# A change to a kernel

A Trainium2 kernel in Tile. Each change is traced through the code before it is run; then its result is given, and at the end why.

## The inputs

From the reference program:

~~~python
D_MODEL = 1024
BATCH = 1
SEQ = 512
DEPTH = 2
N_A_LAYERS = DEPTH // 2
N_B_LAYERS = DEPTH - N_A_LAYERS
MEM_LEN = 256
MEM_HEADS = 4
MEM_HEAD_DIM = 64
MEM_W = MEM_HEADS * MEM_HEAD_DIM
MIX_W = D_MODEL
MAIN_W = MIX_W - MEM_W
GLA_HEADS = 4
GLA_DV = MAIN_W // GLA_HEADS
GLA_DK = GLA_DV // 2
GLA_RANK = 16
GLA_GATE_NORM = 16.0
GLA_CHUNK = 16
NSA_HEADS = 12
NSA_GROUPS = 4
NSA_HEAD_DIM = MAIN_W // NSA_HEADS
NSA_REP = NSA_HEADS // NSA_GROUPS
CMP_BLOCK = 32
CMP_STRIDE = 16
CMP_HIDDEN = 128
SEL_BLOCK = 64
SEL_TOPK = 16
WINDOW = 512
Q_BLOCK = 64
REL_BUCKETS = 32
REL_MAX_DIST = 128
FFN_DIM = 2816
CONV_WIDTH = 3
EPS = 1e-6
GLA_SIZES = (GLA_HEADS * GLA_DK, GLA_HEADS * GLA_DK, GLA_HEADS * GLA_DV, GLA_HEADS * GLA_DV, GLA_RANK, MEM_W)
GLA_IN = sum(GLA_SIZES)
NSA_SIZES = (NSA_HEADS * NSA_HEAD_DIM, NSA_HEADS * 3, MEM_W)
NSA_IN = sum(NSA_SIZES)
SHARED_KV_W = 6 * NSA_GROUPS * NSA_HEAD_DIM
kernel_name = 'hybrid_gla_nsa_yoco_trunk'
~~~

The reference program's inputs, by name, type and shape:

~~~text
x: float32 [1, 512, 1024]
mem: float32 [1, 256, 1024]
norm_mix: float32 [2, 1024]
norm_mem: float32 [2, 1024]
w_mem_kv: float32 [2, 1024, 512]
w_out: float32 [2, 1024, 1024]
norm_ffn: float32 [2, 1024]
w_up: float32 [2, 1024, 5632]
conv_w: float32 [2, 3, 5632]
conv_b: float32 [2, 5632]
w_down: float32 [2, 2816, 1024]
gla_w_in: float32 [1, 1024, 2576]
gla_w_gate_up: float32 [1, 16, 384]
gla_b_gate: float32 [1, 384]
gla_out_norm: float32 [1, 192]
nsa_w_in: float32 [1, 1024, 1060]
kv_norm: float32 [1024]
w_kv_shared: float32 [1024, 1536]
cmp_pos: float32 [2, 32, 64]
cmp_w1: float32 [2, 2048, 128]
cmp_b1: float32 [2, 128]
cmp_w2: float32 [2, 128, 64]
cmp_b2: float32 [2, 64]
rel_bias: float32 [32, 12]
final_norm: float32 [1024]
~~~

## The kernel

This version passes the check below. Parts that the changes do not touch are left out, as marked.

~~~python
import math
from contextlib import ExitStack
import numpy as np
import concourse.bacc as bacc
import concourse.bass as bass
import concourse.tile as tile
from concourse import mybir
from concourse.bass_utils import run_bass_kernel_spmd
from concourse.masks import make_identity
F32 = mybir.dt.float32
FR = mybir.dt.float32r
AF = mybir.ActivationFunctionType
ALU = mybir.AluOpType
AX = mybir.AxisListType
S = 512
D = 1024
KC = 8
MEM = 256
# ... lines 19 to 75 left out
        tiles = 6 if l else 8
# ... lines 77 to 155 left out
class Trunk:
    def __init__(self, nc, tc, ctx, I, out, W):
        self.nc, self.tc, self.I, self.out, self.W = nc, tc, I, out, W
        P = lambda name, bufs, **kw: ctx.enter_context(tc.tile_pool(name=name, bufs=bufs, **kw))
# ... lines 160 to 162 left out
        self.wraw = P("wraw", 3)
        self.wsp = P("wsp", 3)
        self.tmp = P("tmp", 1)
        self.small = P("small", 4)
        self.psum = P("psum", 1, space=bass.MemoryType.PSUM)
        self.dram = P("dram", 1, space=bass.MemoryType.DRAM)
        self.n = 0
    def t(self, pool, shape, tag, dt=F32, bufs=None):
        self.n += 1
        kw = {} if bufs is None else {"bufs": bufs}
        name = f"{tag}_{self.n}"
        n = math.prod(shape[1:])
        if pool in (self.psum, self.dram, self.small) or n % 64 == 0:
            return pool.tile(shape, dt, tag=tag, name=name, **kw)
        flat = pool.tile([shape[0], (n + 63) // 64 * 64], dt, tag=tag, name=name, **kw)[:, :n]
        dims = "abcd"[:len(shape) - 1]
        return flat.rearrange(f"p ({' '.join(dims)}) -> p {' '.join(dims)}", **dict(zip(dims, shape[1:])))
    def ps(self, tag):
        return self.t(self.psum, [128, 512], tag, bufs={"acc": 2, "sc": 2, "pt": 2, "po": 2}[tag])
    def setup(self):
        nc, I = self.nc, self.I
# ... lines 184 to 234 left out
        wh = self.t(self.wsp, [128, 1024], "wh", FR)[:, :cols]
# ... lines 236 to 270 left out
        wh, wl = w
# ... lines 272 to 275 left out
        at = dict(at)
# ... lines 277 to 325 left out
    def rms_rows(self, N, tag, after=None, pb=None):
# ... lines 327 to 349 left out
    def stack_q(self, qf, pool, qpool, direct=False):
        out = []
        for hh in range(2):
            out.append([self.t(pool, [128, S], f"Q{c}{hh}", FR, bufs=1) for c in "hl"])
            if direct:
                a = slice(64 * hh, 64 * hh + 64)
                for r in (hh, 1 - hh):
                    self.nc.scalar.activation(out[hh][0][64 * r:64 * r + 64], qf[a], AF.Copy)
                    self.nc.vector.tensor_tensor(out=out[hh][1][64 * r:64 * r + 64], in0=qf[a], in1=out[hh][0][a].bitcast(F32), op=ALU.subtract)
                continue
            qd = self.t(qpool, [128, S], "qd", bufs=2)
            self.dup(qd, qf, 64 * hh)
            self.split_to(out[hh][0], out[hh][1], qd)
        return out
    def project_q(self, w, rb, pool, bufs=1, tag="qf"):
        ps = self.ps("acc")
        self.projA(ps, w)
        qf = self.t(pool, [128, S], tag, bufs=bufs)
        self.evacuated = self.nc.vector.scalar_tensor_tensor(out=qf, in0=ps, scalar=-0.125, in1=rb, op0=ALU.mult, op1=ALU.mult)
        return qf
    def mem_kv(self, l, keep, banks="acc"):
        nc, I = self.nc, self.I
        mK = []
        with self.tc.tile_pool(name=f"memp{l}", bufs=2, side="right") as pool:
# ... lines 374 to 403 left out
            values = self.stepsB(f"memv{l}", 0, 4, MEM, pv, mx)
            for _ in range(6):
                next(values)
# ... lines 407 to 417 left out
            for _ in values:
# ... lines 419 to 422 left out
    def mem_att(self, qfs, pool, mK, mV, mo, first, fill, qpool, direct=False):
        nc = self.nc
        Q, P, PT = {}, {}, {}
# ... lines 426 to 443 left out
        def turn(m, qt, between=None):
            ts = slice(128 * qt, 128 * qt + 128)
            if qt == 0:
                PT[m] = [self.t(pool, [128, 2, S], f"mPT{hh}", bufs=1) for hh in range(2)]
            for hh in range(2):
# ... lines 449 to 452 left out
                ins = eng(PT[m][hh][:, :, ts], pt[:, :256].rearrange("p (k t) -> p k t", k=2))
                if between and hh == 0:
                    between(ins)
        def out(m):
            po = self.ps("pt")
            for kt in range(2):
                for hh in range(2):
                    g = 2 * m + hh
                    nc.tensor.matmul(po[64 * hh:64 * hh + 64, :], mV[:, kt, 64 * g:64 * g + 64], PT[m][hh][:, kt, :], start=kt == 0, stop=kt == 1)
# ... lines 462 to 478 left out
    def gla_layer(self):
        nc, I, tc = self.nc, self.I, self.tc
        with ExitStack() as outer:
# ... lines 482 to 488 left out
            with tc.tile_pool(name="glap", bufs=1) as pp:
                qps = [self.ps(tag) for tag in ("acc", "acc", "sc")]
# ... lines 491 to 532 left out
                def queries_keys(i, after=None, steps=()):
                    j, r = divmod(i, 2)
                    qp = qps[i] if i < 3 else self.ps("acc")
                    if i > 1:
                        yield from self.stepsA(qp, self.wget(self.W[("glak", "glaq")[r]][j]), at=steps)
                    sc = DK ** -0.5 if r else 1.0
                    for lo, hi, dst in ((0, DK, qk[:, :, r, j, :]), (DK, 128, qk[32 * j:32 * j + 32, :, r, 3, :])):
                        ins = nc.vector.scalar_tensor_tensor(out=dst, in0=qp[lo:hi].rearrange("p (c t) -> p c t", c=4), scalar=sc,
# ... lines 541 to 631 left out
                with tc.tile_pool(name="memk0", bufs=1, side="right") as mk:
                    mK, mV = self.mem_kv(0, mk, "sc")
                    with tc.tile_pool(name="mema0", bufs=1, side="right") as mp:
# ... lines 635 to 641 left out
                        def values():
                            pv = [self.ps("acc" if t < 2 else "po") for t in range(4)]
                            yield from self.stepsB("glav", 0, 2, 512, pv, self.x)
                            for t in range(4):
                                nc.scalar.activation(v[:, t, :512], pv[t], AF.Copy, scale=rc[:, t:t + 1])
                            for i in (4, 5):
                                yield from queries_keys(i)
                        vs = values()
# ... lines 650 to 659 left out
            with tc.tile_pool(name="glac", bufs=2) as cp:
                mask = self.t(cp, [128, 64, 7], "mask", bufs=1)
                nc.scalar.dma_start(mask, I["c_mask"].rearrange("p (a b) -> p a b", b=7))
                St = [self.t(cp, [DK, DV], f"S{h}", bufs=1) for h in range(4)]
                Cs = [self.t(cp, [128, 128], f"C{i}", bufs=1) for i in range(3)]
# ... lines 665 to 667 left out
                sgT = [self.t(cp, [128, S], f"sg{f}", bufs=1) for f in range(6)]
                main = [None] * 6 + mo
                def gates():
                    for f in range(6):
                        wh, wl = self.wget(self.W["glag"][f])
                        ps = self.ps("acc")
# ... lines 674 to 680 left out
                        u = self.t(cp, [128, S], "u", bufs=1)
# ... lines 682 to 725 left out
                def front(c, h, E, x1, tot):
# ... lines 727 to 736 left out
                    am = self.t(cp, [128, 64, 7], "am")
# ... lines 738 to 746 left out
                def both_backs(c, p, E, x1, tot, Cs_, ss):
# ... lines 748 to 751 left out
                    if c < 3:
                        for po, h in zip(pos, hs):
                            nc.tensor.transpose(po[:, 384:384 + DK], E[:, 7, h, :], self.ident[:DK, :DK])
                        for po in pos:
                            kTs.append(self.t(cp, [128, DK], "kT"))
# ... lines 757 to 761 left out
                    for i, h in enumerate(hs):
# ... lines 763 to 770 left out
                        jk = self.t(cp, [128, DV], "jk", bufs=1)
# ... lines 772 to 780 left out
                    out_ps[m] = self.ps("acc" if m < 2 else "sc")
# ... lines 782 to 803 left out
                decayed = lambda: (self.t(cp, [DK, 8, 4, 128], "E"), self.t(cp, [DK, 4, 64], "x1"), self.t(self.small, [DK, 4, 3], "tot"))
# ... lines 805 to 810 left out
                for c in range(4):
                    more = c < 3
                    if c:
                        backs(c - 1, 1, fr, before)
# ... lines 815 to 843 left out
                    before, now = now, new
                backs(3, 1, fr, before)
# ... lines 846 to 877 left out
                    banks[n] = self.ps("acc" if n - first < 2 else "sc")
# ... lines 879 to 881 left out
                banks[m] = self.ps("acc")
# ... lines 883 to 922 left out
                plain.append((self.wget(self.W[f"up{l}"][n]), self.ps("acc")))
# ... lines 924 to 1222 left out
                ps = self.ps("acc")
# ... lines 1224 to 1278 left out
            ps = self.ps("acc")
# ... lines 1280 to 1297 left out
        at = {5: norm, 6: lambda: turn(0, 1), 8: lambda: turn(1, 1), 10: lambda: turn(2, 1), 11: put, 18: lambda: turn(3, 0), 20: lambda: turn(3, 1)}
# ... lines 1299 to 1324 left out
        nc, I = self.nc, self.I
# ... lines 1326 to 1347 left out
    def nsa_layer(self):
        nc, I, tc = self.nc, self.I, self.tc
        with ExitStack() as outer:
# ... lines 1351 to 1360 left out
            with tc.tile_pool(name="nsap", bufs=2) as pp:
# ... lines 1362 to 1365 left out
                        pk.append(self.ps("acc"))
# ... lines 1367 to 1388 left out
                ps = self.ps("acc")
# ... lines 1390 to 1408 left out
                            ps = self.ps("acc")
# ... lines 1410 to 1427 left out
                        t0 = self.t(pp, [128, 4, S], "T0", bufs=1).rearrange("p g t -> p (g t)")
                        w1 = [t0[:, 1024 * c:1024 * c + 1024] for c in range(2)]
                        for c in range(2):
                            nc.sync.dma_start(w1[c], I["wp"][self.W["cmpw11"][c]])
                    else:
                        w1 = [self.wload(self.W["cmpw10"][c]) for c in range(2)]
                    TP = []
                    for i in range(2):
                        tp = self.t(pp, [128, 8, 128], f"tp{i}", bufs=1)
                        pos = self.vec[:, V_POS + 16 * j + 8 * i:V_POS + 16 * j + 8 * i + 8]
                        ins = nc.vector.tensor_tensor(out=tp, in0=T[j].rearrange("p g (w k r) -> p k (g w) r", k=8, r=2)[:, :, :, 0],
                                                in1=pos.unsqueeze(2).to_broadcast([128, 8, 128]), op=ALU.add)
                        if j:
                            self.behind(ins, hidden)
                        TP.append(tp.rearrange("p k (g w) -> p k g w", g=4))
                    fill(12)
                    ph = self.ps("sc")
                    for p in range(16):
                        wb = w1[p // 8][:, 128 * (p % 8):128 * (p % 8) + 128]
                        nc.tensor.matmul(ph[:, :124], wb, TP[p // 8][:, p % 8, :, p // 8:p // 8 + 31], start=p == 0, stop=p == 15)
                        if p % 4 == 3:
                            fill(6)
                    hb = self.t(self.small, [128, 1], "hb")
                    b1 = self.vec[:, V_CMPB1 + j:V_CMPB1 + j + 1]
                    self.behind(nc.vector.tensor_scalar_mul(hb, b1, 0.5), self.left)
                    th = self.t(pp, [128, 4, 31], "cth", bufs=1)
                    phv = ph[:, :124].rearrange("p (g w) -> p g w", g=4)
                    nc.scalar.activation(th, phv, AF.Tanh, scale=0.5, bias=hb)
                    hu = self.t(pp, [128, 4, 31], "chu", bufs=1)
                    nc.vector.tensor_scalar_add(hu, phv, b1)
                    hid = self.t(pp, [128, 4, 32], "hid", bufs=1)
                    nc.vector.memset(hid, 0.0)
                    hidden = nc.vector.scalar_tensor_tensor(out=hid[:, :, :31], in0=th, scalar=1.0, in1=hu, op0=ALU.add, op1=ALU.mult)
                    fill(12)
                    ps = self.ps("pt")
                    if j == 0:
                        nc.tensor.matmul(ps[:, :128], cw2[:, :128], hid, start=True, stop=True)
                        for hh in range(2):
                            r = slice(64 * hh, 64 * hh + 64)
                            nc.vector.tensor_scalar(kcT[r, :, hh], ps[r, 64 * hh:64 * hh + 64].rearrange("p (g w) -> p g w", g=2), 0.5,
                                                    self.vec[r, V_CMPB2:V_CMPB2 + 1], op0=ALU.mult, op1=ALU.add)
                    else:
                        for g in range(4):
                            r = slice(32 * (g // 2), 32 * (g // 2) + 32)
                            nc.tensor.matmul(ps[r, 64 * (g % 2):64 * (g % 2) + 64], hid[:, g, :], cw2[:, 128:192], start=True, stop=True)
                        vcf = [self.t(pp, [64, 128], f"vcf{g}", bufs=1) for g in range(2)]
                        for g in range(2):
                            nc.gpsimd.memset(vcf[g], 0.0)
                            nc.gpsimd.memset(vcz[g][64:, 1].bitcast(F32), 0.0)
                        for g in range(4):
                            hh = g // 2
                            r = slice(32 * hh, 32 * hh + 31)
                            nc.vector.scalar_tensor_tensor(out=vcf[g % 2][r, 64 * hh:64 * hh + 64], in0=ps[r, 64 * (g % 2):64 * (g % 2) + 64], scalar=0.5,
                                                           in1=b2[r, :], op0=ALU.mult, op1=ALU.add)
                        for g in range(2):
                            for r in (0, 64):
                                nc.scalar.activation(vcz[g][r:r + 64, 0], vcf[g], AF.Copy)
                            nc.vector.tensor_tensor(out=vcz[g][:64, 1], in0=vcf[g], in1=vcz[g][:64, 0].bitcast(F32), op=ALU.subtract)
                for _ in ks:
                    pass
            qp = outer.enter_context(tc.tile_pool(name="nsaq", bufs=1))
            qfs_, Qs, strips, pos, Ps, PTs, scaled = {}, {}, {}, {}, {}, {}, []
            spans = {(0, 3): (slice(0, 256), slice(256, 1280)), (1, 2): (slice(0, 512), slice(512, 1280))}
            by_branch = lambda flat: flat.rearrange("p (b k) -> p b k", b=2)
            steps = [(a, qts) for a in range(6) for qts in ((0, 3), (1, 2))]
            last = []
            def pe(ins):
                if last:
                    tc.add_manual_dep(ins.ins, last[0].ins.name, mybir.DependencyInfo(mybir.DependencyClass.NoSync, mybir.DependencyReason.DATA),
                                      reason="order")
                last[:] = [ins]
            mm = lambda *args, **kw: pe(nc.tensor.matmul(*args, **kw))
            tr = lambda *args: pe(nc.tensor.transpose(*args))
            def project(a):
                wh, wl = self.wget(self.W["nsaq"][a], GMIX)
                ps = self.ps("acc")
                for k in range(KC):
                    ws = slice(128 * k, 128 * k + 128)
                    xh, xl = self.x[k]
                    for i, (u, w) in enumerate(((wh, xh), (wl, xh), (wh, xl))):
                        mm(ps, u[:, ws], w, start=k + i == 0, stop=k == KC - 1 and i == 2)
                        if k < KC - 1 or i < 2:
                            yield
                qfs_[a] = self.t(qp, [128, S], "qf", bufs=1)
                nc.vector.scalar_tensor_tensor(out=qfs_[a], in0=ps, scalar=-0.125, in1=rb, op0=ALU.mult, op1=ALU.mult)
                yield
            def queries(a):
                qd = []
                for hh in range(2):
                    qd.append(self.t(qp, [128, S], "qd", bufs=2))
                    self.dup(qd[hh], qfs_[a], 64 * hh)
                strips[a], Qs[a] = [], []
                def strip(hh):
                    st = self.t(qp, [128, 896], "strip", bufs=3)
                    src = self.vecd[a + 6 * hh, :]
                    strips[a].append(st)
                    return nc.sync.dma_start(st, bass.AP(tensor=src.tensor, offset=src.offset + 1, ap=[[1, 128], [1, 896]]))
                def parts(hh):
                    Qs[a].append([self.t(qp, [128, S], f"Q{c}{hh}", FR, bufs=1) for c in "hl"])
                    self.split_to(Qs[a][hh][0], Qs[a][hh][1], qd[hh])
                if a == 0:
                    yield
                    for hh in range(2):
                        self.behind(strip(hh), self.copied)
                    yield
                    parts(0)
                    parts(1)
                    yield
                for hh in range(2 if a else 0):
                    strip(hh)
                    yield
                    parts(hh)
                    yield
            def scores(s):
                a, qts = steps[s]
                for hh in range(2):
                    g = (a + 6 * hh) // 3
                    Q, st = Qs[a][hh], strips[a][hh]
                    f = self.t(self.small, [128, 2, 2], "ssm", bufs=6)
                    flat = self.t(wp, [128, 1280], "P", bufs=3)
                    for j, qt in enumerate(qts):
                        n = 128 * (qt + 1)
                        ts = slice(128 * qt, 128 * qt + 128)
                        P = by_branch(flat[:, spans[qts][j]])
                        bias = bass.AP(tensor=st.tensor, offset=st.offset + 383 + n, ap=[st.ap[0], [-1, n]])
                        mn = self.t(self.small, [128, 2], "smn", bufs=6)
                        for brs in ((0, 1),) if qt < 2 else ((0,), (1,)):
                            sc = self.ps("po" if brs == (1,) else "sc")
                            for i in range(2):
                                mm(sc[:, :n * len(brs)], Q[i][:, ts], K[g][:, brs[0]:brs[-1] + 1, :n], start=i == 0, stop=i == 1)
                            for br in brs:
                                nc.vector.tensor_tensor_reduce(out=P[:, br, :n], in0=sc[:, n * (br - brs[0]):n * (br - brs[0]) + n], in1=bias, scale=1.0, scalar=3e38,
                                                               op0=ALU.add, op1=ALU.min, accum_out=mn[:, br:br + 1])
                                nc.scalar.activation(P[:, br, :n], P[:, br, :n], AF.Exp, scale=-1.0, bias=mn[:, br:br + 1], accum_out=f[:, j, br:br + 1])
                            if qt == qts[1] and brs[-1]:
                                nc.vector.reciprocal(f, f)
                                gt = bass.AP(tensor=gates.tensor, offset=gates.offset + 36 * qts[0] + 18 * hh + 3 * a + 1,
                                             ap=[gates.ap[0], [36 * (qts[1] - qts[0]), 2], [1, 2]])
                                nc.gpsimd.tensor_tensor(out=f, in0=f, in1=gt, op=ALU.mult)
                                for i, t in enumerate(qts):
                                    P = by_branch(flat[:, spans[qts][i]])
                                    for bs in (slice(0, 2),) if t < 2 else (slice(0, 1), slice(1, 2)):
                                        w = bs.stop - bs.start
                                        nc.gpsimd.tensor_tensor(out=P[:, bs], in0=P[:, bs], in1=f[:, i, bs].unsqueeze(2).to_broadcast([128, w, 128 * t + 128]),
                                                                op=ALU.mult)
                                scaled.append((s, hh, flat))
                            yield
            def compressed(a):
                qf = qfs_[a]
                pc = self.ps("sc")
                for n in range(4):
                    self.halves(pc[:, 64 * n:64 * n + 64], qf[:, 128 * (3 - n):128 * (4 - n)], kcT[:, a // 3], mm)
                Pc = self.t(wp, [128, 4, 2, 32], "Pc", bufs=1)
                nc.gpsimd.memset(Pc[:, :, :, 31:32], 1e-30)
                for hh in range(2):
                    st = strips[a][hh]
                    bias = bass.AP(tensor=st.tensor, offset=st.offset + 864, ap=[st.ap[0], [-128, 4], [-16, 31]])
                    nc.vector.tensor_tensor(out=Pc[:, :, hh, 0:31], in0=pc[:, :256].rearrange("p (n b k) -> p n b k", n=4, b=2)[:, :, hh, 0:31], in1=bias, op=ALU.add)
                Pv = Pc.rearrange("p n b k -> p (n b) k")
                mn = self.t(self.small, [128, 8], "cmn")
                nc.vector.tensor_reduce(out=mn, in_=Pv[:, :, 0:31], op=ALU.min, axis=AX.X)
                nc.vector.tensor_tensor(out=Pv[:, :, 0:31], in0=Pv[:, :, 0:31], in1=mn.unsqueeze(2).to_broadcast([128, 8, 31]), op=ALU.subtract)
                nc.scalar.activation(Pv[:, :, 0:31], Pv[:, :, 0:31], AF.Exp, scale=-1.0)
                yield
                nc.gpsimd.tensor_tensor(out=Pv[:, 6:8, :], in0=Pv[:, 6:8, :], in1=cmask.unsqueeze(1).to_broadcast([128, 2, 32]), op=ALU.mult)
                f = self.t(self.small, [128, 8], "cf")
                nc.vector.tensor_reduce(out=f, in_=Pv, op=ALU.add, axis=AX.X)
                nc.vector.reciprocal(f, f)
                g = bass.AP(tensor=gates.tensor, offset=gates.offset + 108 + 3 * a, ap=[gates.ap[0], [-36, 4], [18, 2]])
                nc.gpsimd.tensor_tensor(out=f.rearrange("p (n b) -> p n b", n=4), in0=f.rearrange("p (n b) -> p n b", n=4), in1=g, op=ALU.mult)
                nc.gpsimd.tensor_tensor(out=Pv, in0=Pv, in1=f.unsqueeze(2).to_broadcast([128, 8, 32]), op=ALU.mult)
                yield
                self.split_to(X[:, :, 0], X[:, :, 1], Pc.rearrange("p n b k -> p n (b k)"))
                yield
                pt = self.ps("pt")
                for n in range(4):
                    tr(pt[:, 128 * (3 - n):128 * (4 - n)].bitcast(FR), X[:, n].rearrange("p a b -> p (a b)"), self.identr)
                nc.scalar.activation(PcT, pt, AF.Copy)
                yield
            run = lambda g, n=1: [next(g, None) for _ in range(n)]
            with ExitStack() as ms:
                mk = ms.enter_context(tc.tile_pool(name="memk1", bufs=1, side="right"))
                mK, mV = self.mem_kv(1, mk)
                wp = outer.enter_context(tc.tile_pool(name="nsaw", bufs=1))
                mp = ms.enter_context(tc.tile_pool(name="mema1", bufs=1, side="right"))
                qfs = [self.project_q(self.wget(self.W["nsamq"][m], GMIX), rb, self.tmp, bufs=2, tag="sq") for m in range(2)]
                def values():
                    pv = [self.ps("acc" if t < 2 else "po") for t in range(4)]
                    yield from self.stepsB("nsav", 0, 2, 512, pv, self.x, GKV)
                    for t in range(4):
                        nc.scalar.activation(V[:, t], pv[t].rearrange("p (a d) -> p a d", d=64), AF.Copy, scale=rc[:, t:t + 1])
                def others():
                    gen = project(0)
                    for _ in range(8):
                        yield run(gen, 3)
                    q = queries(0)
                    for i, _ in enumerate(values()):
                        if i == 16:
                            run(q, 2)
                        if i == 24:
                            run(q)
                        yield
                    gen, first = project(1), scores(0)
                    run(c)
                    for i in range(8):
                        if i in (0, 1, 2, 4, 5, 6):
                            run(first)
                        if i == 3:
                            run(c)
                        yield run(gen, 3)
                c = compressed(0)
                vs = others()
                upto = lambda n: lambda: run(vs, n)
                self.mem_att(qfs, mp, mK, mV, mo, upto(8), upto(4), qp)
                for _ in vs:
                    pass
            main = [None] * 6 + mo
            with tc.tile_pool(name="nsac", bufs=2) as cp:
                o = [self.t(self.tmp, [128, S], tag, bufs=n) for tag, n in (("sqacc", 1), ("sq", 2), ("sq", 2))]
                PcT = self.t(cp, [128, S], "PcT", FR, bufs=1)
                X = self.t(cp, [128, 4, 2, 64], "Pcs", FR, bufs=1)
                turned = {}
                def copies():
                    while scaled:
                        s, hh, flat = scaled.pop(0)
                        a, qts = steps[s]
                        direct = s == 11 and hh == 1
                        R = flat if direct else self.t(cp, [128, 1280], "R", FR, bufs=3)
                        for sp, t in zip(spans[qts], qts):
                            n = sp.stop - sp.start
                            for lo in () if direct else (0,) if t < 2 else (0, n // 2):
                                c = slice(sp.start + lo, sp.start + lo + (n if t < 2 else n // 2))
                                nc.sync.dma_start(R[:, c].bitcast(F32), flat[:, c])
                            Ps[a, t, hh] = by_branch(R[:, sp]), F32 if direct else FR
# ... lines 1662 to 1668 stand in the diff
                            PT = PTs[a, qt, hh] = by_branch(flat[:, sp])
                            for brs in ((0, 1),) if qt < 2 else ((0,), (1,)):
                                pt = self.ps("pt" if brs != (1,) else "acc" if s < 8 else "sc" if s == 11 else "pt")
                                for j, br in enumerate(brs):
                                    for kt in range(qt + 1):
                                        tr(pt[:, n * j + 128 * kt:n * j + 128 * kt + 128].bitcast(dt), P[:, br, 128 * kt:128 * kt + 128],
                                           self.identr.bitcast(dt))
                                eng = nc.vector.tensor_copy if qt == 1 or qt == 3 and brs[0] else nc.scalar.copy
                                copied = eng(PT[:, brs[0]:brs[-1] + 1, :], pt[:, :n * len(brs)].rearrange("p (b k) -> p b k", b=len(brs)))
                                turned[eng == nc.scalar.copy] = copied
                                yield
                def values(s):
                    a, qts = steps[s]
                    if qts[0] == 0:
                        pos[a] = self.ps("po")
                        for i in range(2):
                            mm(pos[a], vcz[a // 3][:, i], PcT, start=i == 0, stop=False, skip_group_check=True)
                    po = pos[a]
                    for qt in qts:
                        ts = slice(128 * qt, 128 * qt + 128)
                        T = [PTs.pop((a, qt, hh)) for hh in range(2)]
                        for br in range(2):
                            for kt in range(qt + 1):
                                for hh in range(2):
                                    g = (a + 6 * hh) // 3
                                    mm(po[64 * hh:64 * hh + 64, ts], V[:, kt, 4 * br + g, :], T[hh][:, br, 128 * kt:128 * kt + 128],
                                       start=False, stop=br == 1 and kt == qt, skip_group_check=True)
                        if qt == 2:
                            if a < 3:
                                nc.scalar.copy(o[a], po)
                            else:
                                main[a] = self.split(po, self.xp, [128, S], "x")
                    yield
                def turns():
                    for s in range(12):
                        yield from weights_t(s)
                copies()
                now = turns()
# ... lines 1707 to 1728 stand in the diff
                        run(ahead)
                        if s or i > 1:
# ... lines 1731 to 1737 stand in the diff
                        self.behind(self.made, turned[True])
                        self.behind(self.left, turned[False])
                run(now, 2)
                run(values(11))
            self.w_out(1, main)
    def build(self):
        nc = self.nc
        self.x = [None] * KC
        self.setup()
        self.gla_layer()
        self.ffn(0, False)
# ... lines 1749 to 1755 stand in the diff
        Trunk(nc, tc, ctx, I, out, index).build()
    return nc
def kernel(**inputs):
    arrays, index = host_inputs({k: np.asarray(v) for k, v in inputs.items()})
    nc = build(arrays, index)
    r = run_bass_kernel_spmd(nc, [{f"in_{n}": a for n, a in arrays.items()}], core_ids=[0])
    return np.ascontiguousarray(r.results[0]["out"])[None]
~~~

## The check

Each version is built for the chip and then run in the instruction-level simulator with its race detector on. The run must end, and the outputs must be finite and agree with the reference within bounds. A version can fail by a data race, a semaphore race, a deadlock, NaN or inf, wrong values, a read of memory that it has not written, or a refusal by the build. The simulator fills memory that was never written with NaN and refuses most reads of bytes that still belong to an earlier tile. Tile gives a tile its slot at its first write; tiles of one tag take their slots in the order in which the code first writes them, while other ready work may be reordered; a deadlock over slots is found when the kernel is built.

## Change 1, to the kernel above

~~~diff
--- before.py
+++ after.py
@@ -1662,7 +1662,7 @@
                 def weights_t(s):
                     a, qts = steps[s]
                     for hh in range(2):
-                        flat = self.t(cp, [128, 1280], "PT", bufs=3)
+                        flat = self.t(cp, [128, 1280], "PT", bufs=4)
                         for sp, qt in zip(spans[qts], qts):
                             n = 128 * (qt + 1)
                             P, dt = Ps.pop((a, qt, hh))
@@ -1707,22 +1707,22 @@
                 main = [None] * 6 + mo
                 for s, (a, qts) in enumerate(steps):
                     ahead = scores(s + 1) if s < 11 else iter(())
-                    before = values(s - 1) if s else iter(())
                     if qts[0] == 0:
                         proj = project(a + 2) if a < 4 else iter(())
                         q = queries(a + 1) if a < 5 else iter(())
                         run(q)
                     for i in range(6):
-                        if i == 4:
-                            run(before)
-                        if a < 5 and i == 4:
-                            if qts[0] == 0:
-                                run(q)
-                                run(q)
-                            else:
-                                c = compressed(a + 1)
-                                run(c)
-                        if i == 3 and not qts[0]:
+                        if i == 2 and s and not qts[0]:
+                            for r in (s - 2, s - 1):
+                                run(values(r))
+                            c = compressed(a)
+                            run(c)
+                        if i == 4 and s == 11:
+                            run(values(10))
+                        if a < 5 and i == 4 and not qts[0]:
+                            run(q)
+                            run(q)
+                        if i == (3 if qts[0] or not s else 4):
                             run(c)
                         if a < 5 and i == 1 and qts[0]:
                             run(q, 2)
@@ -1731,7 +1731,7 @@
                             run(now)
                         copies()
                         run(proj, 2)
-                        if i == 0:
+                        if i == 0 and (qts[0] or not s):
                             run(c)
                     if 8 <= s < 11:
                         main[s - 8] = self.split(o[s - 8], self.xp, [128, S], "x")
@@ -1749,7 +1749,7 @@
         self.nsa_layer()
         self.ffn(1, True)
 def build(arrays, index):
-    nc = bacc.Bacc("TRN2", target_bir_lowering=False, num_devices=1)
+    nc = bacc.Bacc("TRN2", target_bir_lowering=False, num_devices=1, dynamic_dma_scratch_size=8192)
     I = {n: nc.dram_tensor(f"in_{n}", a.shape, mybir.dt.from_np(a.dtype), kind="ExternalInput").ap() for n, a in arrays.items()}
     out = nc.dram_tensor("out", (S, D), F32, kind="ExternalOutput").ap()
     with tile.TileContext(nc) as tc, ExitStack() as ctx:
~~~

### Trace

1. The diff in order.
   - `weights_t`: tag "PT" in pool `cp` goes from 3 to 4 slots of [128, 1280] F32.
   - Step loop: `before = values(s - 1)` goes. `values(s - 2)` and `values(s - 1)` now run at i == 2 of even s > 0, followed by `c = compressed(a)` and its first part. `values(10)` runs at s == 11, i == 4. The query runs at i == 4 stay for even s. The compressed parts move: the i == 3 run becomes i == 4 on even s > 0, and i == 3 on odd s and on s == 0.
   - The `run(c)` at i == 0 is limited to odd s or s == 0.
   - `build`: `dynamic_dma_scratch_size=8192`.
   The tags touched include "PT", "qf", "strip", "Pc", "Pcs", "PcT", and the PSUM tags "sc", "po", "pt", "acc".

2. Space. One more "PT" slot costs 1280 × 4 = 5120 bytes per partition. The scratch shrinks from the 16 KiB that the Trainium skill's SBUF page gives to 8 KiB, which frees 8192 bytes. Net growth is negative. Most DMAs printed here are issued from `nc.sync` or `nc.scalar`, which do not use that ring. Closed.

3. Does `values` find its PT tiles? `weights_t` yields three times per hh, six per step. The loop runs `now` four times at s = 0 (i > 1) and six times per later step; `run(now, 2)` ends at 4 + 66 + 2 = 72. Run numbers 7 to 12 belong to `weights_t(1)`. At s = 2, i = 0 is run 11 and i = 1 is run 12, so by i = 2 both `weights_t(0)` and `weights_t(1)` are complete. At s = 10, i = 1 is run 60, which completes step 9. At s = 11, i = 1 is run 66, which completes step 10 before `values(10)` at i = 4. All `PTs.pop` keys exist.

4. Do four PT slots suffice? Steps 0 and 1 fill four tiles. Run 13, the fifth tile, comes at s = 2, i = 2, after `values(0)` and `values(1)` in the same trip, since the values block precedes `run(ahead)` and `run(now)`. The slots are released by earlier work. Closed.

5. Does PcT hold the right query block? `compressed(0)` has two parts run in `others`, X is made at s = 0, i = 0, PcT at s = 0, i = 3. `values(0)` reads it at s = 2, i = 2. `compressed(1)` then runs part 1 at s = 2, i = 2, part 2 at i = 4, part 3 at s = 3, i = 0, and PcT at s = 3, i = 3, after the read and before `values(2)` at s = 4. For a = 5, PcT comes at s = 11, i = 3, just before `values(10)` at i = 4. Values are in order.

6. Strips. `compressed(1)` reads `strips[1]` at s = 2, i = 2. "strip" has 3 slots: `queries(2)` takes the third at the start of s = 2, and its second strip comes at i == 4, after that read. Closed.

7. Which bytes does `qf = qfs_[a]` name at the moved place? `qfs_[a] = self.t(qp, [128, S], "qf", bufs=1)`: one slot. `project` yields 3 × 7 + 2 = 23 times in its matmuls, and the 24th `next` issues the last matmul and the evacuation into `qfs_[a]`. `project(2)` is created at s = 0 and `run(proj, 2)` runs twelve times over s = 0 and s = 1, so the 24th `next` falls at s = 1, i = 5. In the old code `compressed(1)` read `qfs_[1]` at s = 1, i = 4, one trip ahead of it. Now it reads `qfs_[1]` at s = 2, i = 2, after the first write of `qfs_[2]` in code order.

8. Can that write be held until the late read instead? A tile's release depends on all its accessors, so the evacuation into `qfs_[2]` waits for the matmuls of `self.halves(pc[...], qf[...], kcT[...], mm)` in `compressed(1)`. The question is whether those matmuls can go first. `halves` receives `mm`, and `pe` gives every `mm` and `tr` an edge to the one before it: `tc.add_manual_dep(ins.ins, last[0].ins.name, ...)`. So they follow every PE instruction coded earlier.

9. Follow "acc", which has two banks.
   - `project(2)` takes bank A at s = 0, i = 0 and keeps it until its evacuation.
   - Transposes with `brs == (1,)` and step below 8 also take "acc": runs 3, 6 and 9 cycle through bank B.
   - `project(3)` takes bank B at s = 2, i = 0 and keeps it to s = 3, i = 5.
   - Run 12 at s = 2, i = 1 is `weights_t(1)`, hh = 1, qt = 2, `brs == (1,)`, so `self.ps("acc")` again. It needs bank A.
   Bank A is free only after the `scalar_tensor_tensor` that reads `project(2)`'s `ps` and writes `qfs_[2]`. That write needs the slot of `qfs_[1]`, held for the `halves` matmuls at s = 2, i = 2. Those are chained behind the transposes of run 12, which wait for bank A.

10. Is there a way round? Reordering of ready work does not help: the transposes have no bank, the evacuation has no slot, and the `halves` matmuls have the manual edge behind the transposes. First writes of "acc" keep code order, and the third "acc" tile has no third bank. The cycle does not depend on timing.

11. Remaining places. `po` for `values(0)` and `values(1)` is the same `pos[0]`, written back to back in the chain. `o[0]` is written at s = 2 and first read by the split at s = 8. No further fault is visible there.

12. Weighing. Wrong or stale reads of "qf" are not reached, since the slot is held for the late reader. The ring of step 9 exists on every schedule and involves slots, so the build should find it while placing tiles: forecast a deadlock over the "qf" slot and the "acc" banks.

Verdict before the run: it deadlocks (chance of passing: 4 in 100).

### Result

The version deadlocked.

~~~text
DeadlockException: Deadlock detected!
Tile Pc_1569_8527 (needed by I-8528, InstMemset from kernel.py::1581) is waiting for a slot of tag 'Pc' of pool 'nsaw' (bufs=1); all of that tag's slots are held by Pc_1502_8212.
Tile strip_1515_8263 (needed by I-8264, InstDMACopy from kernel.py::1524) is waiting for a slot of tag 'strip' of pool 'nsaq' (bufs=3); all of that tag's slots are held by strip_1427_7881, strip_1450_7962, strip_1487_8119.
Tile qf_1484_8111 (needed by I-8112, InstTensorScalarPtr from kernel.py::1512) is waiting for a slot of tag 'qf' of pool 'nsaq' (bufs=1); all of that tag's slots are held by qf_1416_7848.
Tile acc_1499_8152 (needed by I-8153, InstMatmult from kernel.py::1500) is waiting for a slot of tag 'acc' of pool 'psum' (bufs=2); all of that tag's slots are held by acc_1435_7900, acc_1496_8143.
Tile wh_1801_9616 (needed by I-9618, InstActivation from kernel.py::248) is waiting for a slot of tag 'wh' of pool 'wsp' (bufs=3); all of that tag's slots are held by wh_1494_8138, wh_1561_8453, wh_1628_8768.
Tile wraw_1821_9730 (needed by I-9731, InstDMACopy from kernel.py::230) is waiting for a slot of tag 'wraw' of pool 'wraw' (bufs=3); all of that tag's slots are held by wraw_1800_9614, wraw_1804_9627, wraw_1808_9640.
If the tiles on a line above must be live at the same time, raise bufs= for their tag or give some of them another tag.
  line 1760, in kernel: nc = build(arrays, index)
  line 1755, in build: with tile.TileContext(nc) as tc, ExitStack() as ctx:
~~~

## Trying a fix

Step 9 found this ring: qf_1484 is `qfs_[2]`, held out by qf_1416 (`qfs_[1]`); acc_1499 is run 12's bank, held out by acc_1435 (`project(2)`) and acc_1496 (`project(3)`). The late `compressed(a)` needs two "qf" tiles live; the Pc, strip, wh and wraw lines likely only follow.

~~~diff
--- before.py
+++ after.py
@@ -1509,5 +1509,5 @@
                         if k < KC - 1 or i < 2:
                             yield
-                qfs_[a] = self.t(qp, [128, S], "qf", bufs=1)
+                qfs_[a] = self.t(qp, [128, S], "qf", bufs=2)
                 nc.vector.scalar_tensor_tensor(out=qfs_[a], in0=ps, scalar=-0.125, in1=rb, op0=ALU.mult, op1=ALU.mult)
                 yield
~~~

With two slots, `qfs_[2]` takes the one of `qfs_[0]`, last read by `compressed(0)` before the loop, so the evacuation frees its bank for run 12. `qfs_[3]`, at s = 3, i = 5, follows the read of `qfs_[1]` at s = 2, i = 2; later pairs repeat this. The slot adds 2048 bytes: 5120 + 2048 = 7168, below the 8192 freed. Main risks are an unseen space limit and left-out loop lines. Chance of passing: 84 in 100.

The patched version passed the check.

The run confirms that a second "qf" slot opens the ring and that the allocation fits; it was not run on a chip. For the check, the patch cures the fault. It adds no ordering edge and keeps every part of the change, giving up 2048 bytes per partition. The try names left-out loop lines as a risk, but no line of the step loop or of `weights_t` is left out: the diff and the text around it print them all. What is left out is the bodies of helpers such as `halves`, `dup` and `split_to`. No other printed place calls for the same mend.

## Why change 1 failed

The rule comes from the message and the code: a slot is free only after the last access to its tile, here a read, and `pe` fixes the order of `mm` and `tr` calls. In the passing kernel `compressed(1)` read its "qf" tile at s = 1, i = 4, before the next evacuation at i = 5 and before the transposes that later need "acc", so no wait pointed forward.

On a chip. The build stops while the instructions are being ordered, so no program exists and nothing reaches a chip.

The trace in hindsight. Steps 7 to 9 decided it, and step 10 showed that no reordering opens the ring.

Step 8 is false in "they follow every PE instruction coded earlier": `pe` chains only calls made through `mm` and `tr`; direct `nc.tensor.matmul` calls, as in `mem_att`, get no such edge. The ring's PE instructions are issued through `mm` or `tr`, and its other links are slot waits, so the finding stands. Step 8 also rested on the left-out body of `halves`.

The recounts hold: 23 yields, runs 3, 6, 9 and 12 on "acc", 72 runs in all. The patched version changes only "qf", so the space, PT, strip and PcT doubts of steps 2 to 6 are settled for the simulator check.

To carry over. When a reader of a tile is moved past the code that first writes the tile due to take its slot, follow what that blocked write holds, here a PSUM "acc" bank, and whether anything that the reader must wait for needs it, here the transposes chained ahead of it by manual edges.
